# Depthwise convolution recast as an even/odd two-phase fast FIR over 1024-token blocks, with the unit-0 left operands kept in DRAM and elementwise work moved between VectorE and GpSimd

A Trainium2 kernel in Tile, reviewed for correctness before it was run.

## The reference

~~~python
import math
import jax, jax.numpy as jnp
from jax import lax
import numpy as np
D_MODEL = 1024
BATCH = 1
SEQ = 4096
DEPTH = 1
D_PLE = 256
D_MIX = D_MODEL
D_CONV = D_MIX // 2
D_SGU = D_MIX - D_CONV
CONV_GROUPS = 8
CONV_WIDTH = 31
N_SGU_HEADS = 8
SGU_HEAD_DIM = D_SGU // N_SGU_HEADS
CHUNK = 128
LN_EPS = 1e-5
ALPHA = (2 * DEPTH) ** 0.25
BETA = (8 * DEPTH) ** -0.25
D_IN = 3 * D_CONV + 3 * D_SGU
kernel_name = "hybrid_conformer_conv_chunked_sgu_deepnorm"
def _layer_norm(x, g, b):
    xf = x.astype(jnp.float32)
    mu = jnp.mean(xf, axis=-1, keepdims=True)
    var = jnp.mean(jnp.square(xf - mu), axis=-1, keepdims=True)
    y = (xf - mu) * lax.rsqrt(var + LN_EPS)
    return (y * g.astype(jnp.float32) + b.astype(jnp.float32)).astype(x.dtype)
def _causal_depthwise_conv(a, w, b):
    out = lax.conv_general_dilated(
        a, w[:, None, :].astype(a.dtype),
        window_strides=(1,),
        padding=[(CONV_WIDTH - 1, 0)],
        dimension_numbers=("NWC", "WIO", "NWC"),
        feature_group_count=a.shape[-1])
    return out + b
def _conformer_conv_branch(a_val, a_gate, a_z, conv_w, conv_b, ln_g, ln_b):
    a = a_val * jax.nn.sigmoid(a_gate)
    a = _causal_depthwise_conv(a, conv_w, conv_b)
    a = jax.nn.silu(_layer_norm(a, ln_g, ln_b))
    return a * jax.nn.silu(a_z)
def _chunked_sgu_branch(b_u, b_v, b_z, ln_g, ln_b, w_s, b_s):
    bsz, seq, _ = b_u.shape
    u = jax.nn.gelu(b_u, approximate=False)
    v = _layer_norm(jax.nn.gelu(b_v, approximate=False), ln_g, ln_b)
    vh = v.reshape(bsz, seq // CHUNK, CHUNK, N_SGU_HEADS, SGU_HEAD_DIM)
    mask = jnp.tril(jnp.ones((CHUNK, CHUNK), dtype=bool))
    w = jnp.where(mask[None], w_s, jnp.zeros((), w_s.dtype))
    sv = jnp.einsum("hts,bcshd->bcthd", w, vh)
    sv = sv + jnp.transpose(b_s)[None, None, :, :, None]
    sv = sv.reshape(bsz, seq, D_SGU)
    return (u * sv) * jax.nn.silu(b_z)
def setup_inputs(seed: int = 0) -> dict:
    key = jax.random.key(seed)
    ks = jax.random.split(key, 20)
    f32 = jnp.float32
    nrm = lambda k, shape, s: jax.random.normal(k, shape, f32) * s
    return {
        "x": nrm(ks[0], (BATCH, SEQ, D_MODEL), 1.0),
        "p": nrm(ks[1], (DEPTH, BATCH, SEQ, D_PLE), 1.0),
        "ln_emb_g": 1.0 + nrm(ks[2], (D_MODEL,), 0.02),
        "ln_emb_b": nrm(ks[3], (D_MODEL,), 0.02),
        "w_in": nrm(ks[4], (DEPTH, D_MODEL, D_IN), D_MODEL ** -0.5),
        "conv_w": nrm(ks[5], (DEPTH, CONV_WIDTH, D_CONV), CONV_WIDTH ** -0.5),
        "conv_b": nrm(ks[6], (DEPTH, D_CONV), 0.02),
        "conv_ln_g": 1.0 + nrm(ks[7], (DEPTH, D_CONV), 0.02),
        "conv_ln_b": nrm(ks[8], (DEPTH, D_CONV), 0.02),
        "sgu_ln_g": 1.0 + nrm(ks[9], (DEPTH, D_SGU), 0.02),
        "sgu_ln_b": nrm(ks[10], (DEPTH, D_SGU), 0.02),
        "w_s": nrm(ks[11], (DEPTH, N_SGU_HEADS, CHUNK, CHUNK), CHUNK ** -0.5),
        "b_s": 1.0 + nrm(ks[12], (DEPTH, N_SGU_HEADS, CHUNK), 0.02),
        "w_out": nrm(ks[13], (DEPTH, D_MIX, D_MODEL), BETA * D_MIX ** -0.5),
        "post_ln_g": 1.0 + nrm(ks[14], (DEPTH, D_MODEL), 0.02),
        "post_ln_b": nrm(ks[15], (DEPTH, D_MODEL), 0.02),
        "w_ple": nrm(ks[16], (DEPTH, D_PLE, D_MODEL), D_PLE ** -0.5),
        "w_ple_gate": nrm(ks[17], (DEPTH, D_MODEL, D_MODEL), D_MODEL ** -0.5),
        "b_ple_gate": nrm(ks[18], (DEPTH, D_MODEL), 0.02),
    }
def reference(x, p, ln_emb_g, ln_emb_b, w_in, conv_w, conv_b, conv_ln_g, conv_ln_b,
              sgu_ln_g, sgu_ln_b, w_s, b_s, w_out, post_ln_g, post_ln_b,
              w_ple, w_ple_gate, b_ple_gate):
    splits = [D_CONV, 2 * D_CONV, 3 * D_CONV, 3 * D_CONV + D_SGU, 3 * D_CONV + 2 * D_SGU]
    h = _layer_norm(x, ln_emb_g, ln_emb_b)
    for i in range(DEPTH):
        proj = jnp.einsum("bsd,de->bse", h, w_in[i])
        a_val, a_gate, a_z, b_u, b_v, b_z = jnp.split(proj, splits, axis=-1)
        y_a = _conformer_conv_branch(a_val, a_gate, a_z, conv_w[i], conv_b[i],
                                     conv_ln_g[i], conv_ln_b[i])
        y_b = _chunked_sgu_branch(b_u, b_v, b_z, sgu_ln_g[i], sgu_ln_b[i], w_s[i], b_s[i])
        y = jnp.concatenate([y_a, y_b], axis=-1)
        mix = jnp.einsum("bse,ed->bsd", y, w_out[i])
        h = _layer_norm(ALPHA * h + mix, post_ln_g[i], post_ln_b[i])
        pe = jnp.einsum("bsk,kd->bsd", p[i], w_ple[i])
        gate = jax.nn.sigmoid(jnp.einsum("bsd,de->bse", h, w_ple_gate[i]) + b_ple_gate[i])
        h = h + gate * pe
    return h
_first_inputs = setup_inputs
def setup_inputs(seed=0):
    import zlib
    import numpy as np
    out = dict(_first_inputs(seed))
    spreads = {}
    factors = {'ln_emb_g': 3.013,
     'ln_emb_b': 3.255,
     'conv_b': 8.0,
     'conv_ln_g': 8.0,
     'conv_ln_b': 8.0,
     'sgu_ln_g': 8.0,
     'sgu_ln_b': 8.0,
     'b_s': 8.0,
     'post_ln_g': 3.197,
     'post_ln_b': 3.19,
     'b_ple_gate': 8.0}
    for name, (base, spread) in spreads.items():
        noise = np.random.default_rng([zlib.crc32(name.encode()), seed]).standard_normal(out[name].shape)
        drawn = base * np.exp(spread * noise) if base else spread * noise
        out[name] = __import__('jax').numpy.asarray(drawn.astype(out[name].dtype))
    for name, factor in factors.items():
        out[name] = (out[name] * factor).astype(out[name].dtype)
    return out
_narrow_inputs = setup_inputs
def setup_inputs(seed=0):
    out = dict(_narrow_inputs(seed))
    wider = {'conv_ln_g': 11.63,
     'conv_ln_b': 12.0,
     'sgu_ln_g': 6.43,
     'sgu_ln_b': 6.14,
     'b_s': 4.39,
     'post_ln_g': 3.27,
     'post_ln_b': 3.26,
     'b_ple_gate': 9.54}
    for name, times in wider.items():
        mean = out[name].mean()
        out[name] = (mean + times * (out[name] - mean)).astype(out[name].dtype)
    return out
_drawn_inputs = setup_inputs
def setup_inputs(seed=0):
    import zlib
    import numpy as np
    out = dict(_drawn_inputs(seed))
    spreads = {}
    factors = {}
    for name, (base, spread) in spreads.items():
        noise = np.random.default_rng([zlib.crc32(name.encode()), seed]).standard_normal(out[name].shape)
        drawn = base * np.exp(spread * noise) if base else spread * noise
        out[name] = __import__('jax').numpy.asarray(drawn.astype(out[name].dtype))
    for name, factor in factors.items():
        out[name] = (out[name] * factor).astype(out[name].dtype)
    return out
~~~

## The kernel before

This version passed the check below.

~~~python
from contextlib import ExitStack
import concourse.bass as bass
import concourse.tile as tile
from concourse import mybir
from concourse.masks import make_identity
from concourse._compat import with_exitstack
F32 = mybir.dt.float32
F32R = mybir.dt.float32r
AF = mybir.ActivationFunctionType
ALU = mybir.AluOpType
ADD, SUB, MUL = ALU.add, ALU.subtract, ALU.mult
PSUM = bass.MemoryType.PSUM
DRAM = bass.MemoryType.DRAM
P = 128
S = 4096
D = 1024
KT = D // P
TB = 512
NB = S // TB
C = 512
CT = C // P
W31 = 31
HALO = W31 - 1
NH = 8
HD = C // NH
NP = S // (2 * P)
EPS = 1e-5
ALPHA = 2.0 ** 0.25
ORDER = (1, 5, 6, 3, 7, 2, 4)
ROW = {1: 0, 2: 1, 3: 2, 4: 3, 5: 4, 6: 5, 7: 6}
class Background:
    def __init__(self):
        self.items = []
    def add(self, gen):
        self.items.append(gen)
    def step(self, n):
        while n > 0 and self.items:
            try:
                next(self.items[0])
                n -= 1
            except StopIteration:
                self.items.pop(0)
    def drain(self):
        while self.items:
            self.step(1)
@with_exitstack
def hybrid_layer_kernel(
    ctx: ExitStack,
    tc: tile.TileContext,
    x: bass.AP,
    pT: bass.AP,
    wq: bass.AP,
    wp: bass.AP,
    ws: bass.AP,
    cw: bass.AP,
    cb: bass.AP,
    erow: bass.AP,
    srow: bass.AP,
    crow: bass.AP,
    prow: bass.AP,
    grow: bass.AP,
    bsv: bass.AP,
    out: bass.AP,
):
    nc = tc.nc
    dma = nc.sync.dma_start
    act = nc.scalar.activation
    tt = nc.vector.tensor_tensor
    ptt = nc.gpsimd.tensor_tensor
    stt = nc.vector.scalar_tensor_tensor
    ID = AF.Identity
    const = ctx.enter_context(tc.tile_pool(name="const", bufs=1))
    dram = ctx.enter_context(tc.tile_pool(name="dram", bufs=1, space=DRAM))
    pool = ctx.enter_context(tc.tile_pool(name="pool", bufs=1))
    psum = ctx.enter_context(tc.tile_pool(name="psum", bufs=1, space=PSUM))
    def wtile(name):
        return pool.tile([P, 4, C], F32R, tag="w", name=name, bufs=14)
    def big(shape, name, dt=F32):
        return pool.tile(shape, dt, tag="big", name=name, bufs=7)
    def atile(name):
        return pool.tile([P, 4, P], F32R, tag="a", name=name, bufs=14)
    def utile(shape, name, dt=F32):
        return pool.tile(shape, dt, tag="u", name=name, bufs=8)
    def pbank(tag, name, bufs=1):
        return psum.tile([P, C], F32, tag=tag, name=name, bufs=bufs)
    def sbank(name):
        return pbank("S", name, 2)
    def quad(t):
        return t.rearrange("p (k x) -> p k x", k=4)
    def flat(t):
        return t.rearrange("p k x -> p (k x)")
    ident = const.tile([P, P], F32, name="ident")
    make_identity(nc, ident)
    nhalf = const.tile([P, 2], F32, name="nhalf")
    nc.gpsimd.memset(nhalf, -0.5)
    cw_sb = const.tile([P, CT, W31], F32, name="cw_sb")
    cb_sb = const.tile([P, CT], F32, name="cb_sb")
    bs_sb = const.tile([P, NH], F32, name="bs_sb")
    hT = [dram.tile([2, P, D], F32, name=f"hT{p}") for p in range(NP)]
    zT = [dram.tile([2, P, D], F32, name=f"zT{p}") for p in range(NP)]
    qD = [dram.tile([P, 4, C], F32, name=f"qD{p}") for p in range(NP)]
    aD = [dram.tile([CT, P, TB], F32, name=f"aD{b}") for b in range(NB)]
    cD = [dram.tile([CT, P, TB], F32, name=f"cD{b}") for b in range(NB)]
    uD = [dram.tile([4, P, C], F32, name=f"uD{b}") for b in range(NB)]
    ybD = [dram.tile([2, P, C], F32, name=f"ybD{p}") for p in range(NP)]
    azD = [dram.tile([2, P, C], F32, name=f"azD{p}") for p in range(NP)]
    twD = [None] + [dram.tile([7, P, 4, C], F32, name=f"twD{u}") for u in range(1, 5)]
    def pair(t):
        return t.rearrange("j p d -> p j d")
    def moments(halves, mv):
        st = pool.tile([P, 2, 6], F32, tag="st", name="st", bufs=4)
        for i, h in enumerate(halves):
            nc.vector.bn_stats(st[:, i, :], h)
        nc.vector.bn_aggr(mv, st[:, 0 : len(halves), :])
    def mvtile(n):
        t = pool.tile([P, 2, 2], F32, tag="mv", name="mv", bufs=6)
        return t[:, 0:n, :]
    def scale_bias(mv):
        n = mv.shape[1]
        nb = pool.tile([P, 2], F32, tag="nb", name="nb", bufs=6)
        nc.gpsimd.tensor_scalar(mv[:, :, 1], mv[:, :, 1], EPS, None, op0=ADD)
        nc.gpsimd.tensor_tensor(mv[:, :, 1], mv[:, :, 1], nhalf[:, 0:n], op=ALU.pow)
        stt(nb[:, 0:n], mv[:, :, 0], -1.0, mv[:, :, 1], op0=MUL, op1=MUL)
        return nb
    def split_weight(stg, halves=(nc.vector, nc.gpsimd)):
        hi, lo = wtile("whi"), wtile("wlo")
        for c in range(2):
            cs = slice(2 * c, 2 * c + 2)
            act(hi[:, cs], stg[:, cs], ID)
            halves[c].tensor_tensor(lo[:, cs], stg[:, cs], hi[:, cs].bitcast(F32), op=SUB)
        return hi, lo
    def combos(u):
        for c in range(4):
            q = big([P, 4, C], "bq")
            for i in range(2):
                for j in range(2):
                    dma(q[:, 2 * i + j], wq[u, i, j][:, c])
            yield
            for n, k in ((1, 0), (2, 2), (3, 3)):
                dma(twD[u][ROW[n]][:, c], q[:, k])
            ptt(q[:, 0], q[:, 1], q[:, 0], op=SUB)
            dma(twD[u][ROW[5]][:, c], q[:, 0])
            yield
            ptt(q[:, 1], q[:, 3], q[:, 1], op=SUB)
            dma(twD[u][ROW[7]][:, c], q[:, 1])
            yield
            ptt(q[:, 3], q[:, 3], q[:, 0], op=SUB)
            dma(twD[u][ROW[6]][:, c], q[:, 3])
            yield
            ptt(q[:, 2], q[:, 2], q[:, 3], op=SUB)
            dma(twD[u][ROW[4]][:, c], q[:, 2])
            yield
    def first_operands(W):
        stg = {}
        for ij in ((0, 0), (0, 1), (1, 1), (1, 0)):
            stg[ij] = big([P, 4, C], "wst")
            for c in range(2):
                cs = slice(2 * c, 2 * c + 2)
                dma(stg[ij][:, cs], wq[0][ij][:, cs])
        b11, b12, b22, b21 = (stg[ij] for ij in ((0, 0), (0, 1), (1, 1), (1, 0)))
        def sub(dst, a, b):
            for c, eng in enumerate((nc.vector, nc.gpsimd)):
                cs = slice(2 * c, 2 * c + 2)
                eng.tensor_tensor(dst[:, cs], a[:, cs], b[:, cs], op=SUB)
        W[1] = split_weight(b11)
        sub(b11, b12, b11)
        W[5] = split_weight(b11)
        W[3] = split_weight(b22)
        sub(b12, b22, b12)
        sub(b22, b22, b11)
        W[6] = split_weight(b22)
        W[7] = split_weight(b12)
        W[2] = split_weight(b21)
        sub(b21, b21, b22)
        W[4] = split_weight(b21)
    def left(src, eng):
        hi, lo = atile("ahi"), atile("alo")
        act(hi, src, ID)
        eng.tensor_tensor(lo, src, hi.bitcast(F32), op=SUB)
        return hi, lo
    def left_operands(L, a11, a12, a21, a22):
        L[1] = left(a11, nc.gpsimd)
        yield
        s1 = utile([P, 4, P], "s1")
        tt(s1, a21, a22, op=ADD)
        L[5] = left(s1, nc.gpsimd)
        yield
        s2 = utile([P, 4, P], "s2")
        tt(s2, s1, a11, op=SUB)
        L[6] = left(s2, nc.gpsimd)
        yield
        s4 = utile([P, 4, P], "s4")
        tt(s4, a12, s2, op=SUB)
        L[3] = left(s4, nc.gpsimd)
        yield
        s3 = utile([P, 4, P], "s3")
        tt(s3, a11, a21, op=SUB)
        L[7] = left(s3, nc.gpsimd)
        yield
        L[2] = left(a12, nc.gpsimd)
        yield
        L[4] = left(a22, nc.gpsimd)
        yield
    def rows_left(L, rows, keep=None):
        zq = big([P, 4, C], "zq") if keep is not None else None
        def turn(n, j, half):
            tp = sbank("tp")
            for kk in range(4):
                k = 4 * half + kk
                nc.tensor.transpose(
                    out=tp[:, kk * P : (kk + 1) * P], in_=rows[:, j, k * P : (k + 1) * P],
                    identity=ident,
                )
            if keep is not None:
                act(zq[:, n], tp, ID)
            return quad(tp)
        t21 = turn(2, 1, 0)
        if keep is None:
            a21 = utile([P, 4, P], "a21")
            act(a21, t21, ID)
        else:
            a21 = quad(zq[:, 2])
        yield
        t22 = turn(3, 1, 1)
        s1 = utile([P, 4, P], "s1")
        tt(s1, t22, a21, op=ADD)
        L[5] = left(s1, nc.gpsimd)
        yield
        L[4] = left(t22, nc.vector)
        yield
        t11 = turn(0, 0, 0)
        L[1] = left(t11, nc.vector)
        yield
        s2 = utile([P, 4, P], "s2")
        tt(s2, s1, t11, op=SUB)
        L[6] = left(s2, nc.gpsimd)
        yield
        s3 = utile([P, 4, P], "s3")
        tt(s3, t11, a21, op=SUB)
        L[7] = left(s3, nc.gpsimd)
        yield
        t12 = turn(1, 0, 1)
        s4 = utile([P, 4, P], "s4")
        tt(s4, t12, s2, op=SUB)
        L[3] = left(s4, nc.gpsimd)
        yield
        L[2] = left(t12, nc.vector)
        if keep is not None:
            dma(keep, zq)
        yield
    def product(ps, n, L, W, start):
        ah, al = L[n]
        wh, wl = W[n]
        kw = dict(skip_group_check=True)
        for k in range(4):
            nc.tensor.matmul(ps, lhsT=ah[:, k, :], rhs=wh[:, k, :], start=start and k == 0, stop=False, **kw)
            nc.tensor.matmul(ps, lhsT=ah[:, k, :], rhs=wl[:, k, :], start=False, stop=False, **kw)
            nc.tensor.matmul(ps, lhsT=al[:, k, :], rhs=wh[:, k, :], start=False, stop=k == 3, **kw)
    def open_banks():
        z = atile("zero")
        nc.gpsimd.memset(z.bitcast(F32), 0.0)
        for tag in ("A", "D"):
            nc.tensor.matmul(pbank(tag, "seed"), lhsT=z[:, 0, :], rhs=flat(z), start=True, stop=True)
    def group(L, W, add, to12, to22, between, scale=None):
        def plus(dst, ps, i):
            if add is None:
                act(dst, ps, ID)
            elif scale is None:
                tt(dst, ps, add[i], op=ADD)
            else:
                stt(dst, add[i], scale, ps, op0=MUL, op1=ADD)
        pb = pbank("B", "pb")
        pe = pbank("E", "pe")
        product(pb, 1, L, W, True)
        product(pe, 5, L, W, True)
        pa = pbank("A", "pa")
        plus(pa, pb, 0)
        s5 = utile([P, C], "s5")
        plus(s5, pe, 3)
        between(0)
        product(pb, 6, L, W, False)
        u2 = utile([P, C], "u2")
        plus(u2, pb, 1)
        between(1)
        product(pe, 3, L, W, False)
        tt(to12, pe, u2, op=ADD)
        between(2)
        product(pb, 7, L, W, False)
        pd = pbank("D", "pd")
        plus(pd, pb, 2)
        tt(to22, pb, s5, op=ADD)
        between(3)
        product(pa, 2, L, W, False)
        between(4)
        product(pd, 4, L, W, False)
        between(5)
        return pa, pd
    def conv(b, u):
        cts = (2 * u, 2 * u + 1)
        aa = []
        for ct in cts:
            a = pool.tile([P, HALO + TB], F32, tag="ca", name="ca", bufs=4)
            if b == 0:
                nc.gpsimd.memset(a[:, 0:HALO], 0.0)
            else:
                dma(a[:, 0:HALO], aD[b - 1][ct][:, TB - HALO :])
            dma(a[:, HALO:], aD[b][ct])
            aa.append(a)
        accs = [pbank("acc", "acc", 2) for _ in cts]
        for t in range(W31):
            for ct, a, acc in zip(cts, aa, accs):
                w = cw_sb[:, ct, t : t + 1]
                src = a[:, t : t + TB]
                if t == 0:
                    nc.vector.tensor_scalar(acc, src, w, cb_sb[:, ct : ct + 1], op0=MUL, op1=ADD)
                else:
                    stt(src if t == W31 - 1 else acc, src, w, acc, op0=MUL, op1=ADD)
                yield
        for ct, a in zip(cts, aa):
            dma(cD[b][ct], a[:, HALO:])
        convolved.append((b, u))
    convolved = []
    bg = Background()
    bg_x = Background()
    bg_w = Background()
    bg_conv = Background()
    bg_post = Background()
    def load_operands(u, W):
        for n in ORDER:
            stg = big([P, 4, C], "wst")
            dma(stg, twD[u][ROW[n]])
            W[n] = split_weight(stg)
            yield
    def broadcast(src, n, name, tile_of=big):
        t = tile_of([P, n, src.shape[-1]], name)
        for i in range(n):
            dma(t[:, i], src[i : i + 1, :].partition_broadcast(P))
        return t
    def unit(u, L, W, next_left, next_first, body, quota, conv_quota):
        for p in range(NP):
            Lnext, Wnext = {}, {}
            last = p + 1 == NP
            if not last:
                bg.add(next_left(p + 1, Lnext))
            elif next_first is not None:
                bg.add(next_first(Lnext))
                bg_w.drain()
                bg_w.add(load_operands(u + 1, Wnext))
            def between(i):
                bg.step(quota)
                bg_post.step(2)
                bg_x.step(1)
                if last and u + 1 < 5:
                    bg_w.step(2 if i == 5 else 1)
                else:
                    bg_w.step(1)
                bg_conv.step(conv_quota)
            body(p, L, W, between)
            bg.drain()
            bg_x.drain()
            if last:
                bg_w.drain()
                W = Wnext
            L = Lnext
        return L, W
    X = {}
    def load_x(p):
        X[p] = big([P, 2, D], "xr")
        for j in range(2):
            dma(X[p][:, j], x[(2 * p + j) * P : (2 * p + j + 1) * P, :])
    def h_rows(p, eng):
        r = X[p]
        mv = mvtile(2)
        for j in (1, 0):
            moments([r[:, j, 0:C], r[:, j, C:]], mv[:, j, :])
        yield
        nb = scale_bias(mv)
        for j in (1, 0):
            act(r[:, j], r[:, j], ID, scale=mv[:, j, 1:2], bias=nb[:, j : j + 1])
            eng.tensor_tensor(r[:, j], r[:, j], eb[:, 0], op=MUL)
            eng.tensor_tensor(r[:, j], r[:, j], eb[:, 1], op=ADD)
            dma(hT[p][j], r[:, j])
            yield
    load_x(0)
    W = {}
    eb = broadcast(erow, 2, "eb")
    for _ in h_rows(0, nc.vector):
        pass
    open_banks()
    L = {}
    for _ in rows_left(L, X.pop(0), qD[0]):
        pass
    first_operands(W)
    dma(cw_sb, cw)
    dma(cb_sb, cb)
    dma(bs_sb, bsv)
    load_x(1)
    for _ in h_rows(1, nc.gpsimd):
        pass
    def left_a(p, L):
        return rows_left(L, X.pop(p), qD[p])
    def load_quads(p):
        t = big([P, 4, C], "zq")
        dma(t, qD[p])
        return t
    def left_q(p, L):
        zq = load_quads(p)
        yield
        yield from left_operands(L, *(quad(zq[:, n]) for n in range(4)))
    def a_out(p, c):
        for j in range(2):
            tp = sbank("ta")
            for ct in range(CT):
                nc.tensor.transpose(
                    out=tp[:, ct * P : (ct + 1) * P], in_=c[j][:, ct * P : (ct + 1) * P],
                    identity=ident,
                )
            at = utile([P, CT, P], "at")
            act(at, quad(tp), ID)
            t0 = (2 * (p % 2) + j) * P
            dma(aD[p // 2][:, :, t0 : t0 + P].rearrange("c p t -> p c t"), at)
            yield
    def body_a(p, L, W, between):
        if p + 2 < NP:
            load_x(p + 2)
            bg_x.add(h_rows(p + 2, nc.gpsimd))
        if p == 1:
            bg_w.add(combos(1))
        c12, c22 = utile([P, C], "c12"), utile([P, C], "c22")
        pa, pd = group(L, W, None, c12, c22, between)
        for ps, c in ((pa, c12), (pd, c22)):
            act(c, c, AF.Sigmoid)
            tt(c, ps, c, op=MUL)
        bg_post.drain()
        bg_post.add(a_out(p, (c12, c22)))
        if p % 2 == 1:
            b = p // 2
            if b > 0:
                bg_conv.add(conv(b - 1, 0))
                bg_conv.add(conv(b - 1, 1))
    L, W = unit(0, L, W, left_a, lambda L: left_q(0, L), body_a, 2, 2)
    bg_post.drain()
    for u in range(2):
        bg_conv.add(conv(NB - 1, u))
    sgb = [broadcast(srow[i : i + 1, :], 1, "sgb", utile) for i in range(2)]
    wsx = big([P, 2, NH, P], "wsx", F32R)
    wsf = big([P, NH, P], "wsf")
    dma(wsf, ws)
    nc.gpsimd.affine_select(
        out=wsf, in_=wsf, pattern=[[0, NH], [1, P]], compare_op=ALU.is_ge,
        fill=0.0, base=0, channel_multiplier=-1,
    )
    act(wsx[:, 0], wsf, ID)
    tt(wsx[:, 1], wsf, wsx[:, 0].bitcast(F32), op=SUB)
    V = {}
    def mix(b, g4, vh, vl):
        for hp in range(NH // 2):
            sp = sbank("sp").rearrange("p (i t d) -> p i t d", i=2, t=4)
            for i in range(2):
                h = 2 * hp + i
                hc = slice(h * HD, (h + 1) * HD)
                nc.tensor.matmul(sp[:, i], lhsT=wsx[:, 0, h], rhs=vh[:, :, hc], start=True, stop=False)
                nc.tensor.matmul(sp[:, i], lhsT=wsx[:, 0, h], rhs=vl[:, :, hc], start=False, stop=False)
                nc.tensor.matmul(sp[:, i], lhsT=wsx[:, 1, h], rhs=vh[:, :, hc], start=False, stop=True)
            for i in range(2):
                h = 2 * hp + i
                hc = slice(h * HD, (h + 1) * HD)
                stt(g4[:, :, hc], sp[:, i], bs_sb[:, h : h + 1], g4[:, :, hc], op0=ADD, op1=MUL)
            yield
        dma(pair(uD[b]), g4)
    def body_b(p, L, W, between):
        if p == 1:
            bg_w.add(combos(2))
        if p % 2 == 0:
            V["h"], V["l"] = big([P, 4, C], "vh", F32R), big([P, 4, C], "vl", F32R)
        c12, c22 = utile([P, C], "v1"), utile([P, C], "v2")
        def norm_v(j, v):
            i = 2 * (p % 2) + j
            act(v, v, AF.Gelu)
            mv = mvtile(1)
            moments([v], mv[:, 0, :])
            nb = scale_bias(mv)
            act(v, v, ID, scale=mv[:, 0, 1:2], bias=nb[:, 0:1])
            ptt(v, v, sgb[0][:, 0], op=MUL)
            ptt(v, v, sgb[1][:, 0], op=ADD)
            act(V["h"][:, i], v, ID)
            ptt(V["l"][:, i], v, V["h"][:, i].bitcast(F32), op=SUB)
        def between_b(i):
            if i == 2:
                norm_v(0, c12)
            elif i == 3:
                norm_v(1, c22)
            between(i)
        pa, pd = group(L, W, None, c12, c22, between_b)
        bg_post.drain()
        if p % 2 == 0:
            V["g"] = big([P, 4, C], "g4")
        for j, ps in ((0, pa), (1, pd)):
            act(V["g"][:, 2 * (p % 2) + j], ps, AF.Gelu)
        if p % 2 == 1:
            bg_post.add(mix(p // 2, V["g"], V["h"], V["l"]))
    L, W = unit(1, L, W, left_q, lambda L: left_q(0, L), body_b, 2, 3)
    bg_post.drain()
    def body_c(p, L, W, between):
        if p == 1:
            bg_w.add(combos(3))
        us = big([P, 2, C], "us")
        dma(us, pair(uD[p // 2][2 * (p % 2) : 2 * (p % 2) + 2]))
        az = big([P, 2, C], "az")
        pa, pd = group(L, W, None, az[:, 0], az[:, 1], between)
        act(az, az, AF.Silu)
        dma(pair(azD[p]), az)
        for j, ps in ((0, pa), (1, pd)):
            zz = utile([P, C], "zz")
            act(zz, ps, AF.Silu)
            ptt(us[:, j], us[:, j], zz, op=MUL)
        dma(pair(ybD[p]), us)
    Y, CZ, H = {}, {}, {}
    def load_y(p):
        b, q = p // 2, p % 2
        while (b, 1) not in convolved:
            bg_conv.step(1)
        cz = big([P, 2, 2, C], "cz")
        dma(
            cz[:, 0].rearrange("p a (c t) -> p (a c) t", c=2),
            cD[b][:, :, 256 * q : 256 * q + 256].rearrange("c p t -> p c t"),
        )
        dma(cz[:, 1], pair(azD[p]))
        CZ[p] = cz
        Y[p] = big([P, 2, D], "y")
        dma(Y[p][:, :, C:], pair(ybD[p]))
    def y_rows(p):
        load_y(p)
        yield
        cz, y = CZ.pop(p), Y[p]
        cc = cz[:, 0].rearrange("p a (c t) -> p (a c) t", c=2)
        for j in (1, 0):
            tp = sbank("tc")
            for ct in range(CT):
                nc.tensor.transpose(
                    out=tp[:, ct * P : (ct + 1) * P], in_=cc[:, ct, j * P : (j + 1) * P],
                    identity=ident,
                )
            mv = mvtile(1)
            moments([tp], mv[:, 0, :])
            nb = scale_bias(mv)
            ya = y[:, j, 0:C]
            act(ya, tp, ID, scale=mv[:, 0, 1:2], bias=nb[:, 0:1])
            yield
            ptt(ya, ya, cgb[0][:, 0], op=MUL)
            ptt(ya, ya, cgb[1][:, 0], op=ADD)
            act(ya, ya, AF.Silu)
            ptt(ya, ya, cz[:, 1, j], op=MUL)
            yield
    def left_y(p, L):
        return rows_left(L, Y.pop(p))
    def load_h(p):
        H[p] = big([P, 2, D], "hr")
        dma(H[p], pair(hT[p]))
    def first_y(L):
        for _ in y_rows(0):
            yield
        yield from left_y(0, L)
        load_h(0)
    cgb = []
    def first_y_(L):
        for i in range(2):
            cgb.append(broadcast(crow[i : i + 1, :], 1, "cgb", utile))
        yield from first_y(L)
    L, W = unit(2, L, W, left_q, first_y_, body_c, 2, 4)
    for _ in y_rows(1):
        pass
    def body_d(p, L, W, between):
        if p == 1:
            bg_w.add(combos(4))
        h = H.pop(p)
        if p + 1 < NP:
            load_h(p + 1)
        if p + 2 < NP:
            bg_x.add(y_rows(p + 2))
        z = big([P, 2, D], "z")
        pa, pd = group(
            L, W, [h[:, 0, 0:C], h[:, 0, C:], h[:, 1, 0:C], h[:, 1, C:]],
            z[:, 0, C:], z[:, 1, C:], between, scale=ALPHA,
        )
        for j, ps in ((0, pa), (1, pd)):
            mv = mvtile(1)
            moments([ps, z[:, j, C:]], mv[:, 0, :])
            nb = scale_bias(mv)
            for dst, src in ((z[:, j, 0:C], ps), (z[:, j, C:], z[:, j, C:])):
                act(dst, src, ID, scale=mv[:, 0, 1:2], bias=nb[:, 0:1])
            dma(zT[p][j], z[:, j])
    Z = {}
    def load_z(p):
        Z[p] = big([P, 2, D], "zr")
        dma(Z[p], pair(zT[p]))
    def z_rows(p):
        load_z(p)
        yield
        for j in (1, 0):
            ptt(Z[p][:, j], Z[p][:, j], pb_[0][:, 0], op=MUL)
            ptt(Z[p][:, j], Z[p][:, j], pb_[0][:, 1], op=ADD)
            yield
    pb_ = []
    def first_z(L):
        pb_.append(broadcast(prow, 2, "prow"))
        yield from z_rows(0)
        yield from rows_left(L, Z[0])
    L, W = unit(3, L, W, left_y, first_z, body_d, 2, 2)
    wp_hi, wp_lo = big([P, 2, D], "wph", F32R), big([P, 2, D], "wpl", F32R)
    wps = big([P, 2, D], "wps")
    dma(wps, wp.rearrange("k p e -> p k e"))
    for k in range(2):
        act(wp_hi[:, k], wps[:, k], ID)
        tt(wp_lo[:, k], wps[:, k], wp_hi[:, k].bitcast(F32), op=SUB)
    gb = broadcast(grow, 1, "gb")[:, 0]
    for _ in z_rows(1):
        pass
    def left_z(p, L):
        return rows_left(L, Z[p])
    def body_e(p, L, W, between):
        rows = Z.pop(p)
        if p + 2 < NP:
            bg_x.add(z_rows(p + 2))
        pf = utile([P, 2, 256], "pf")
        dma(pf, pT[p])
        ph, pl = utile([P, 2, 256], "ph", F32R), utile([P, 2, 256], "pl", F32R)
        act(ph, pf, ID)
        tt(pl, pf, ph.bitcast(F32), op=SUB)
        c12, c22 = utile([P, C], "c12"), utile([P, C], "c22")
        def gate(j, half, src):
            cs = slice(half * C, (half + 1) * C)
            sg = src if half else utile([P, C], "sg")
            act(sg, src, AF.Sigmoid)
            pp = sbank("pp")
            ts = slice(j * P, (j + 1) * P)
            for k in range(2):
                for l, r in ((ph, wp_hi), (ph, wp_lo), (pl, wp_hi)):
                    nc.tensor.matmul(
                        pp, lhsT=l[:, k, ts], rhs=r[:, k, cs],
                        start=k == 0 and l is ph and r is wp_hi, stop=k == 1 and l is pl,
                    )
            tt(sg, pp, sg, op=MUL)
            tt(rows[:, j, cs], rows[:, j, cs], sg, op=ADD)
            dma(out[2 * p + j][:, cs], rows[:, j, cs])
        def between_e(i):
            if i == 3:
                gate(0, 1, c12)
            elif i == 4:
                gate(1, 1, c22)
            between(i)
        pa, pd = group(L, W, [gb[:, 0:C], gb[:, C:]] * 2, c12, c22, between_e)
        gate(0, 0, pa)
        gate(1, 0, pd)
    unit(4, L, W, left_z, None, body_e, 2, 0)
_OUT = (S // P, P, D)
def kernel(**inputs):
    import numpy as np
    import concourse.bacc as _bacc
    import concourse.tile as _tile
    from concourse import mybir as _mybir
    from concourse.bass_utils import run_bass_kernel_spmd as _run
    g = {k: np.asarray(v) for k, v in inputs.items()}
    w_in = g["w_in"][0]
    def cols(*offsets):
        return np.concatenate([w_in[:, o * C : (o + 1) * C] for o in offsets], axis=1)
    def quarters(w):
        return w.reshape(2, 4, P, 2, C).transpose(0, 3, 2, 1, 4)
    def per_part(v, n):
        return v.reshape(n, P).T
    units = [cols(0, 1), cols(3, 4), cols(5, 2), g["w_out"][0], g["w_ple_gate"][0]]
    arrays = {
        "x": g["x"].reshape(S, D),
        "pT": g["p"].reshape(NP, 256, 2, P).transpose(0, 3, 2, 1),
        "wq": np.stack([quarters(w) for w in units]),
        "wp": g["w_ple"][0].reshape(2, P, D),
        "ws": g["w_s"][0].transpose(2, 0, 1),
        "cw": g["conv_w"][0].T.reshape(CT, P, W31).transpose(1, 0, 2),
        "cb": per_part(g["conv_b"][0], CT),
        "erow": np.stack([g["ln_emb_g"], g["ln_emb_b"]]),
        "srow": np.stack([g["sgu_ln_g"][0], g["sgu_ln_b"][0]]),
        "crow": np.stack([g["conv_ln_g"][0], g["conv_ln_b"][0]]),
        "prow": np.stack([g["post_ln_g"][0], g["post_ln_b"][0]]),
        "grow": g["b_ple_gate"][:1],
        "bsv": g["b_s"][0].T,
    }
    nc = _bacc.Bacc(
        "TRN2", target_bir_lowering=False, num_devices=1, dynamic_dma_scratch_size=512
    )
    feed, args = {}, []
    for name, a in arrays.items():
        a = np.ascontiguousarray(a)
        feed[f"in_{name}"] = a
        args.append(
            nc.dram_tensor(f"in_{name}", a.shape, _mybir.dt.from_np(a.dtype), kind="ExternalInput").ap()
        )
    args.append(nc.dram_tensor("out_0", _OUT, _mybir.dt.float32, kind="ExternalOutput").ap())
    with _tile.TileContext(nc, schedule_with_timeline_sim=True) as tc:
        hybrid_layer_kernel(tc, *args)
    r = _run(nc, [feed], core_ids=[0])
    return r.results[0]["out_0"].reshape(1, S, D)
~~~

## The change

The 31-tap convolution is the long VectorE chain, so it is split into even and odd samples. A shared sum with taps `w[2k]+w[2k+1]` then serves both phases, and 47 passes of 512 columns cover 1024 tokens where 62 were needed. The seven Strassen left operands of the embedding rows are written to DRAM once and reloaded by `left_kept`, which saves recomputing the sums in units 1 and 2. The freed VectorE time takes over weight splitting and the small layer-norm arithmetic from GpSimd.

~~~diff
--- before.py
+++ after.py
@@ -19,9 +19,12 @@
 NB = S // TB
 C = 512
 CT = C // P
 W31 = 31
-HALO = W31 - 1
+NE = 16
+SB = 1024
+NS = S // SB
+HALO = NE - 1
 NH = 8
 HD = C // NH
 NP = S // (2 * P)
 EPS = 1e-5
@@ -90,18 +93,17 @@
     def flat(t):
         return t.rearrange("p k x -> p (k x)")
     ident = const.tile([P, P], F32, name="ident")
     make_identity(nc, ident)
-    nhalf = const.tile([P, 2], F32, name="nhalf")
-    nc.gpsimd.memset(nhalf, -0.5)
     cw_sb = const.tile([P, CT, W31], F32, name="cw_sb")
+    cs_sb = const.tile([P, CT, NE], F32, name="cs_sb")
     cb_sb = const.tile([P, CT], F32, name="cb_sb")
     bs_sb = const.tile([P, NH], F32, name="bs_sb")
     hT = [dram.tile([2, P, D], F32, name=f"hT{p}") for p in range(NP)]
     zT = [dram.tile([2, P, D], F32, name=f"zT{p}") for p in range(NP)]
-    qD = [dram.tile([P, 4, C], F32, name=f"qD{p}") for p in range(NP)]
-    aD = [dram.tile([CT, P, TB], F32, name=f"aD{b}") for b in range(NB)]
-    cD = [dram.tile([CT, P, TB], F32, name=f"cD{b}") for b in range(NB)]
+    qD = [dram.tile([P, 7, C], F32, name=f"qD{p}") for p in range(NP)]
+    aD = [dram.tile([CT, P, 2, SB // 2], F32, name=f"aD{b}") for b in range(NS)]
+    cD = [dram.tile([CT, P, 2, SB // 2], F32, name=f"cD{b}") for b in range(NS)]
     uD = [dram.tile([4, P, C], F32, name=f"uD{b}") for b in range(NB)]
     ybD = [dram.tile([2, P, C], F32, name=f"ybD{p}") for p in range(NP)]
     azD = [dram.tile([2, P, C], F32, name=f"azD{p}") for p in range(NP)]
     twD = [None] + [dram.tile([7, P, 4, C], F32, name=f"twD{u}") for u in range(1, 5)]
@@ -117,18 +119,20 @@
         return t[:, 0:n, :]
     def scale_bias(mv):
         n = mv.shape[1]
         nb = pool.tile([P, 2], F32, tag="nb", name="nb", bufs=6)
-        nc.gpsimd.tensor_scalar(mv[:, :, 1], mv[:, :, 1], EPS, None, op0=ADD)
-        nc.gpsimd.tensor_tensor(mv[:, :, 1], mv[:, :, 1], nhalf[:, 0:n], op=ALU.pow)
-        stt(nb[:, 0:n], mv[:, :, 0], -1.0, mv[:, :, 1], op0=MUL, op1=MUL)
+        nc.vector.tensor_scalar(mv[:, :, 1], mv[:, :, 1], EPS, -0.5, op0=ADD, op1=ALU.pow)
+        for j in range(n):
+            nc.vector.tensor_scalar(
+                nb[:, j : j + 1], mv[:, j, 0:1], mv[:, j, 1:2], -1.0, op0=MUL, op1=MUL
+            )
         return nb
-    def split_weight(stg, halves=(nc.vector, nc.gpsimd)):
+    def split_weight(stg):
         hi, lo = wtile("whi"), wtile("wlo")
         for c in range(2):
             cs = slice(2 * c, 2 * c + 2)
             act(hi[:, cs], stg[:, cs], ID)
-            halves[c].tensor_tensor(lo[:, cs], stg[:, cs], hi[:, cs].bitcast(F32), op=SUB)
+            tt(lo[:, cs], stg[:, cs], hi[:, cs].bitcast(F32), op=SUB)
         return hi, lo
     def combos(u):
         for c in range(4):
             q = big([P, 4, C], "bq")
@@ -158,11 +162,11 @@
                 cs = slice(2 * c, 2 * c + 2)
                 dma(stg[ij][:, cs], wq[0][ij][:, cs])
         b11, b12, b22, b21 = (stg[ij] for ij in ((0, 0), (0, 1), (1, 1), (1, 0)))
         def sub(dst, a, b):
-            for c, eng in enumerate((nc.vector, nc.gpsimd)):
+            for c in range(2):
                 cs = slice(2 * c, 2 * c + 2)
-                eng.tensor_tensor(dst[:, cs], a[:, cs], b[:, cs], op=SUB)
+                tt(dst[:, cs], a[:, cs], b[:, cs], op=SUB)
         W[1] = split_weight(b11)
         sub(b11, b12, b11)
         W[5] = split_weight(b11)
         W[3] = split_weight(b22)
@@ -177,33 +181,21 @@
         hi, lo = atile("ahi"), atile("alo")
         act(hi, src, ID)
         eng.tensor_tensor(lo, src, hi.bitcast(F32), op=SUB)
         return hi, lo
-    def left_operands(L, a11, a12, a21, a22):
-        L[1] = left(a11, nc.gpsimd)
-        yield
-        s1 = utile([P, 4, P], "s1")
-        tt(s1, a21, a22, op=ADD)
-        L[5] = left(s1, nc.gpsimd)
-        yield
-        s2 = utile([P, 4, P], "s2")
-        tt(s2, s1, a11, op=SUB)
-        L[6] = left(s2, nc.gpsimd)
-        yield
-        s4 = utile([P, 4, P], "s4")
-        tt(s4, a12, s2, op=SUB)
-        L[3] = left(s4, nc.gpsimd)
-        yield
-        s3 = utile([P, 4, P], "s3")
-        tt(s3, a11, a21, op=SUB)
-        L[7] = left(s3, nc.gpsimd)
-        yield
-        L[2] = left(a12, nc.gpsimd)
-        yield
-        L[4] = left(a22, nc.gpsimd)
-        yield
+    def left_kept(p, L):
+        qa, qb = big([P, 4, C], "qa"), big([P, 3, C], "qb")
+        dma(qa, qD[p][:, 0:4])
+        dma(qb, qD[p][:, 4:7])
+        yield
+        for i, n in enumerate(ORDER):
+            L[n] = left(quad((qa[:, i] if i < 4 else qb[:, i - 4])), nc.gpsimd)
+            yield
     def rows_left(L, rows, keep=None):
         zq = big([P, 4, C], "zq") if keep is not None else None
+        def put(n, src):
+            if keep is not None:
+                dma(keep[:, ORDER.index(n)], flat(src))
         def turn(n, j, half):
             tp = sbank("tp")
             for kk in range(4):
                 k = 4 * half + kk
@@ -223,8 +215,9 @@
         yield
         t22 = turn(3, 1, 1)
         s1 = utile([P, 4, P], "s1")
         tt(s1, t22, a21, op=ADD)
+        put(5, s1)
         L[5] = left(s1, nc.gpsimd)
         yield
         L[4] = left(t22, nc.vector)
         yield
@@ -232,22 +225,26 @@
         L[1] = left(t11, nc.vector)
         yield
         s2 = utile([P, 4, P], "s2")
         tt(s2, s1, t11, op=SUB)
+        put(6, s2)
         L[6] = left(s2, nc.gpsimd)
         yield
         s3 = utile([P, 4, P], "s3")
         tt(s3, t11, a21, op=SUB)
+        put(7, s3)
         L[7] = left(s3, nc.gpsimd)
         yield
         t12 = turn(1, 0, 1)
         s4 = utile([P, 4, P], "s4")
         tt(s4, t12, s2, op=SUB)
+        put(3, s4)
         L[3] = left(s4, nc.gpsimd)
         yield
         L[2] = left(t12, nc.vector)
         if keep is not None:
-            dma(keep, zq)
+            for n, i in ((1, 0), (2, 1), (4, 3)):
+                put(n, quad(zq[:, i]))
         yield
     def product(ps, n, L, W, start):
         ah, al = L[n]
         wh, wl = W[n]
@@ -294,32 +291,43 @@
         between(4)
         product(pd, 4, L, W, False)
         between(5)
         return pa, pd
-    def conv(b, u):
-        cts = (2 * u, 2 * u + 1)
-        aa = []
-        for ct in cts:
-            a = pool.tile([P, HALO + TB], F32, tag="ca", name="ca", bufs=4)
-            if b == 0:
-                nc.gpsimd.memset(a[:, 0:HALO], 0.0)
+    def conv(b, ct):
+        n = SB // 2
+        ca = pool.tile([P, 2, HALO + n], F32, tag="ca", name="ca", bufs=2)
+        zy = pool.tile([P, HALO - 1 + n], F32, tag="zy", name="zy", bufs=2)
+        if b == 0:
+            nc.gpsimd.memset(ca[:, :, 0:HALO], 0.0)
+        else:
+            dma(ca[:, :, 0:HALO], aD[b - 1][ct][:, :, n - HALO :])
+        dma(ca[:, :, HALO:], aD[b][ct])
+        e, o = ca[:, 0], ca[:, 1]
+        ptt(zy, e[:, 1:], o[:, 0 : HALO - 1 + n], op=SUB)
+        ptt(e, e, o, op=SUB)
+        even, odd = (pbank("acc", "acc", 2) for _ in range(2))
+        for k in range(NE):
+            w, src = cs_sb[:, ct, k : k + 1], o[:, k : k + n]
+            if k == 0:
+                nc.vector.tensor_scalar(even, src, w, cb_sb[:, ct : ct + 1], op0=MUL, op1=ADD)
             else:
-                dma(a[:, 0:HALO], aD[b - 1][ct][:, TB - HALO :])
-            dma(a[:, HALO:], aD[b][ct])
-            aa.append(a)
-        accs = [pbank("acc", "acc", 2) for _ in cts]
-        for t in range(W31):
-            for ct, a, acc in zip(cts, aa, accs):
-                w = cw_sb[:, ct, t : t + 1]
-                src = a[:, t : t + TB]
-                if t == 0:
-                    nc.vector.tensor_scalar(acc, src, w, cb_sb[:, ct : ct + 1], op0=MUL, op1=ADD)
-                else:
-                    stt(src if t == W31 - 1 else acc, src, w, acc, op0=MUL, op1=ADD)
+                stt(even, src, w, even, op0=MUL, op1=ADD)
+            yield
+        for k in range(NE):
+            if k < NE - 1:
+                src = zy[:, k : k + n]
+                dst = src if k == NE - 2 else odd
+                stt(dst, src, cw_sb[:, ct, 2 * k + 1 : 2 * k + 2], odd if k else even, op0=MUL, op1=ADD)
                 yield
-        for ct, a in zip(cts, aa):
-            dma(cD[b][ct], a[:, HALO:])
-        convolved.append((b, u))
+            src = e[:, k : k + n]
+            stt(
+                src if k == NE - 1 else even, src, cw_sb[:, ct, 2 * k : 2 * k + 1], even,
+                op0=MUL, op1=ADD,
+            )
+            yield
+        dma(cD[b][ct][:, 0], e[:, HALO:])
+        dma(cD[b][ct][:, 1], zy[:, HALO - 1 :])
+        convolved.append((b, ct))
     convolved = []
     bg = Background()
     bg_x = Background()
     bg_w = Background()
@@ -391,58 +399,52 @@
     for _ in rows_left(L, X.pop(0), qD[0]):
         pass
     first_operands(W)
     dma(cw_sb, cw)
+    nc.vector.tensor_copy(cs_sb, cw_sb[:, :, 0::2])
+    tt(cs_sb[:, :, 0 : NE - 1], cs_sb[:, :, 0 : NE - 1], cw_sb[:, :, 1::2], op=ADD)
     dma(cb_sb, cb)
     dma(bs_sb, bsv)
     load_x(1)
-    for _ in h_rows(1, nc.gpsimd):
+    for _ in h_rows(1, nc.vector):
         pass
     def left_a(p, L):
         return rows_left(L, X.pop(p), qD[p])
-    def load_quads(p):
-        t = big([P, 4, C], "zq")
-        dma(t, qD[p])
-        return t
-    def left_q(p, L):
-        zq = load_quads(p)
-        yield
-        yield from left_operands(L, *(quad(zq[:, n]) for n in range(4)))
     def a_out(p, c):
+        at = big([P, CT, 2, P], "at")
         for j in range(2):
             tp = sbank("ta")
             for ct in range(CT):
                 nc.tensor.transpose(
                     out=tp[:, ct * P : (ct + 1) * P], in_=c[j][:, ct * P : (ct + 1) * P],
                     identity=ident,
                 )
-            at = utile([P, CT, P], "at")
-            act(at, quad(tp), ID)
-            t0 = (2 * (p % 2) + j) * P
-            dma(aD[p // 2][:, :, t0 : t0 + P].rearrange("c p t -> p c t"), at)
-            yield
+            act(
+                at[:, :, :, j * 64 : (j + 1) * 64],
+                tp.rearrange("p (c m h) -> p c h m", c=CT, h=2), ID,
+            )
+            yield
+        t0 = (p % 4) * P
+        for ct in range(CT):
+            dma(aD[p // 4][ct][:, :, t0 : t0 + P], at[:, ct])
+        if p % 4 == 3:
+            for ct in range(CT):
+                bg_conv.add(conv(p // 4, ct))
     def body_a(p, L, W, between):
         if p + 2 < NP:
             load_x(p + 2)
             bg_x.add(h_rows(p + 2, nc.gpsimd))
-        if p == 1:
+        if p == 3:
             bg_w.add(combos(1))
         c12, c22 = utile([P, C], "c12"), utile([P, C], "c22")
         pa, pd = group(L, W, None, c12, c22, between)
         for ps, c in ((pa, c12), (pd, c22)):
             act(c, c, AF.Sigmoid)
             tt(c, ps, c, op=MUL)
         bg_post.drain()
         bg_post.add(a_out(p, (c12, c22)))
-        if p % 2 == 1:
-            b = p // 2
-            if b > 0:
-                bg_conv.add(conv(b - 1, 0))
-                bg_conv.add(conv(b - 1, 1))
-    L, W = unit(0, L, W, left_a, lambda L: left_q(0, L), body_a, 2, 2)
+    L, W = unit(0, L, W, left_a, lambda L: left_kept(0, L), body_a, 2, 2)
     bg_post.drain()
-    for u in range(2):
-        bg_conv.add(conv(NB - 1, u))
     sgb = [broadcast(srow[i : i + 1, :], 1, "sgb", utile) for i in range(2)]
     wsx = big([P, 2, NH, P], "wsx", F32R)
     wsf = big([P, NH, P], "wsf")
     dma(wsf, ws)
@@ -498,9 +500,9 @@
         for j, ps in ((0, pa), (1, pd)):
             act(V["g"][:, 2 * (p % 2) + j], ps, AF.Gelu)
         if p % 2 == 1:
             bg_post.add(mix(p // 2, V["g"], V["h"], V["l"]))
-    L, W = unit(1, L, W, left_q, lambda L: left_q(0, L), body_b, 2, 3)
+    L, W = unit(1, L, W, left_kept, lambda L: left_kept(0, L), body_b, 2, 3)
     bg_post.drain()
     def body_c(p, L, W, between):
         if p == 1:
             bg_w.add(combos(3))
@@ -516,30 +518,30 @@
             ptt(us[:, j], us[:, j], zz, op=MUL)
         dma(pair(ybD[p]), us)
     Y, CZ, H = {}, {}, {}
     def load_y(p):
-        b, q = p // 2, p % 2
-        while (b, 1) not in convolved:
+        b, q = p // 4, p % 4
+        while (b, CT - 1) not in convolved:
             bg_conv.step(1)
         cz = big([P, 2, 2, C], "cz")
-        dma(
-            cz[:, 0].rearrange("p a (c t) -> p (a c) t", c=2),
-            cD[b][:, :, 256 * q : 256 * q + 256].rearrange("c p t -> p c t"),
-        )
+        cc = flat(cz[:, 0]).rearrange("p (c h m) -> p c h m", c=CT, h=2)
+        for ct in range(CT):
+            dma(cc[:, ct], cD[b][ct][:, :, P * q : P * (q + 1)])
         dma(cz[:, 1], pair(azD[p]))
         CZ[p] = cz
         Y[p] = big([P, 2, D], "y")
         dma(Y[p][:, :, C:], pair(ybD[p]))
     def y_rows(p):
         load_y(p)
         yield
         cz, y = CZ.pop(p), Y[p]
-        cc = cz[:, 0].rearrange("p a (c t) -> p (a c) t", c=2)
+        cc = flat(cz[:, 0]).rearrange("p (c h m) -> p c h m", c=CT, h=2)
         for j in (1, 0):
             tp = sbank("tc")
             for ct in range(CT):
                 nc.tensor.transpose(
-                    out=tp[:, ct * P : (ct + 1) * P], in_=cc[:, ct, j * P : (j + 1) * P],
+                    out=tp[:, ct * P : (ct + 1) * P],
+                    in_=cc[:, ct, :, j * 64 : (j + 1) * 64].rearrange("p h m -> p m h"),
                     identity=ident,
                 )
             mv = mvtile(1)
             moments([tp], mv[:, 0, :])
@@ -566,9 +568,9 @@
     def first_y_(L):
         for i in range(2):
             cgb.append(broadcast(crow[i : i + 1, :], 1, "cgb", utile))
         yield from first_y(L)
-    L, W = unit(2, L, W, left_q, first_y_, body_c, 2, 4)
+    L, W = unit(2, L, W, left_kept, first_y_, body_c, 2, 3)
     for _ in y_rows(1):
         pass
     def body_d(p, L, W, between):
         if p == 1:
~~~

## The check

The check is the build for the chip, then a run in the instruction-level simulator with its race detector on. The run must end, and the outputs must be finite and agree with the reference within bounds. The ways it can end:

A. it passes
B. a data race: two accesses to the same memory (SBUF, PSUM or DRAM) that nothing orders, a PSUM bank conflict among them
C. a semaphore race: a wait that different increments can meet, or an increment or clear that is not ordered with a wait and can change what the wait sees
D. deadlock or hang: instructions wait on each other for ever, whether the build finds the cycle, the simulator stops, or the run times out
E. NaN or inf turns up in an output or on the way
F. wrong values: finite, but they differ from the reference by more than the check allows
G. a read of memory that was never written or still holds another tile's data, or an access out of bounds
H. the build refuses the kernel: no space, an operand or instruction that the hardware rules do not allow, or a check of the builder such as low-precision accumulation
I. the chip stops the program with an error

## The review, before the run

**SBUF capacity (the place that deserves the least trust).** All SBUF pools are opened on `ctx` and live to the end, and every tag holds `bufs` slots of its largest tile. The bytes per partition therefore add up.
- `w`: 14 × 4·512·4 = 114688.
- `big`: 7 × 8192 = 57344. Among its largest tiles are still `[P, 4, C]`, `wsx` and `cz`.
- `a`: 14 × 2048 = 28672.
- `u`: 8 × 2048 = 16384.
- These four tags come to 217088, and the diff touches none of their counts.

Before the change, `ca` was 4 × 542·4 = 8672. The constants were about 1.1 KB, and `st`, `mv` and `nb` about 0.6 KB with padding. The total was about 227500.

The Trainium skill's SBUF page gives trn2 224 KiB active per partition, which is 229376. The kernel already cuts the DMA scratch with `dynamic_dma_scratch_size=512`, leaving 228864 if that figure is bytes per partition. The old version had little more than 1 KB to spare.

After the change, `ca = pool.tile([P, 2, HALO + n], ..., bufs=2)` is 2 × 2·527·4 = 8432. The new tag `zy = pool.tile([P, HALO - 1 + n], ..., bufs=2)` adds 2 × 526·4 = 4208. Together they take 12640.

217088 + 12640 = 229728, already above 229376 before any constant, statistics tile or scratch is counted. With `ident`, `cw_sb`, the new `cs_sb` (256 bytes) and the small tags, the total is about 231.7 KB. Removing `nhalf` returns almost nothing. No other `bufs` is lowered, so the pool does not fit.

**FIR algebra.** `o[:, k:k+n]` is o[m-15+k] and `zy[:, k:k+n]` is e[m-14+k]-o[m-15+k]. Even output = S + Σw[2k](e-o), and odd output = S + Σw[2k+1]·zy. `cs_sb` has 16 entries, the last being w[30] alone. At k=0 `odd` reads `even` before `even` is updated. The bias enters once, through S. The final in-place passes land on `e[:, 15:]` and `zy[:, 14:]`, which are exactly the slices stored. Correct.

**Bounds and halo.** The largest `zy` slice ends at 14+512 = 526 and the largest `e` slice at 527, both equal to the allocation. Block 0 zeroes the halo of both phases. Later blocks load the last 15 samples per phase.

**Layout.** `a_out` maps token 2m+h to `[c, h, j*64+m]`, with `t0 = (p % 4) * P`, giving 4·128 = 512 per phase. `load_y` reads the same positions back, and the `p h m -> p m h` view restores token order. The transpose now takes a two-free-dimension `in_`. That is a small builder risk.

**Ordering.** `conv(p // 4, ct)` is queued only after the `aD` stores of that block are traced. `load_y` steps until `(b, CT - 1)` is in `convolved`, and `bg_conv` runs generators one at a time. Tile orders the DRAM tiles' writes and reads.

**PSUM.** A, D, B and E take one bank each, S two and acc two, which is eight. `even` and `odd` use the two acc slots, one convolution at a time. Each VectorE instruction has at most one PSUM tensor input.

**`big` slots.** Unit 1 peaks at `wsx`, `vh`, `vl`, `g4`, `qa`, `qb` and `bq`, exactly 7. The old `mix` reads of `vh` and `vl` are traced in between(0) and between(1). The new `vh` is first written at i == 2. This is tight, but no cycle was found.

**Kept operands.** `put` stores n = 5, 6, 7, 3 from the sums and 1, 2, 4 from `zq[:, 0]`, `zq[:, 1]` and `zq[:, 3]`. All seven `ORDER` rows of `qD` are written before `left_kept` reads them.

**Numerics.** `pow` with -0.5 on var+EPS stays finite. The even/odd subtraction costs only a few fp32 roundings.

Chances: A 6%, B 1%, C 0.5%, D 3%, E 0.5%, F 2%, G 1%, H 85.5%, I 0.5%.

Forecast: H

## The result

The version was refused by the build.

~~~text
AssertionError: matmul: the stationary operand (lhsT) lowers to [[2048, 128], [1, 64], [128, 2]], which must be a [K, M] pattern with exactly one free dimension (got 3 dims including the partition dim); slice or rearrange lhsT so its free dims merge (the compiler back end: "RHS AP can only have one free dimension")
  line 42, in step: next(self.items[0])
  line 571, in first_y_: yield from first_y(L)
  line 563, in first_y: for _ in y_rows(0):
  line 541, in y_rows: nc.tensor.transpose(
~~~

## The repair

A later version passed the same check. Against the failing version:

~~~diff
--- before.py
+++ after.py
@@ -83,7 +83,7 @@
     def atile(name):
         return pool.tile([P, 4, P], F32R, tag="a", name=name, bufs=14)
     def utile(shape, name, dt=F32):
-        return pool.tile(shape, dt, tag="u", name=name, bufs=8)
+        return pool.tile(shape, dt, tag="u", name=name, bufs=7)
     def pbank(tag, name, bufs=1):
         return psum.tile([P, C], F32, tag=tag, name=name, bufs=bufs)
     def sbank(name):
@@ -94,6 +94,8 @@
         return t.rearrange("p k x -> p (k x)")
     ident = const.tile([P, P], F32, name="ident")
     make_identity(nc, ident)
+    nhalf = const.tile([P, 2], F32, name="nhalf")
+    nc.gpsimd.memset(nhalf, -0.5)
     cw_sb = const.tile([P, CT, W31], F32, name="cw_sb")
     cs_sb = const.tile([P, CT, NE], F32, name="cs_sb")
     cb_sb = const.tile([P, CT], F32, name="cb_sb")
@@ -102,7 +104,7 @@
     zT = [dram.tile([2, P, D], F32, name=f"zT{p}") for p in range(NP)]
     qD = [dram.tile([P, 7, C], F32, name=f"qD{p}") for p in range(NP)]
     aD = [dram.tile([CT, P, 2, SB // 2], F32, name=f"aD{b}") for b in range(NS)]
-    cD = [dram.tile([CT, P, 2, SB // 2], F32, name=f"cD{b}") for b in range(NS)]
+    cD = [dram.tile([CT, P, SB // P, 2, P // 2], F32, name=f"cD{b}") for b in range(NS)]
     uD = [dram.tile([4, P, C], F32, name=f"uD{b}") for b in range(NB)]
     ybD = [dram.tile([2, P, C], F32, name=f"ybD{p}") for p in range(NP)]
     azD = [dram.tile([2, P, C], F32, name=f"azD{p}") for p in range(NP)]
@@ -120,9 +122,10 @@
     def scale_bias(mv):
         n = mv.shape[1]
         nb = pool.tile([P, 2], F32, tag="nb", name="nb", bufs=6)
-        nc.vector.tensor_scalar(mv[:, :, 1], mv[:, :, 1], EPS, -0.5, op0=ADD, op1=ALU.pow)
+        nc.vector.tensor_scalar(mv[:, :, 1], mv[:, :, 1], EPS, None, op0=ADD)
+        ptt(mv[:, :, 1], mv[:, :, 1], nhalf[:, 0:n], op=ALU.pow)
         for j in range(n):
-            nc.vector.tensor_scalar(
+            nc.gpsimd.tensor_scalar(
                 nb[:, j : j + 1], mv[:, j, 0:1], mv[:, j, 1:2], -1.0, op0=MUL, op1=MUL
             )
         return nb
@@ -295,7 +298,7 @@
     def conv(b, ct):
         n = SB // 2
         ca = pool.tile([P, 2, HALO + n], F32, tag="ca", name="ca", bufs=2)
-        zy = pool.tile([P, HALO - 1 + n], F32, tag="zy", name="zy", bufs=2)
+        zy = pool.tile([P, HALO - 1 + n], F32, tag="zy", name="zy", bufs=1)
         if b == 0:
             nc.gpsimd.memset(ca[:, :, 0:HALO], 0.0)
         else:
@@ -324,8 +327,8 @@
                 op0=MUL, op1=ADD,
             )
             yield
-        dma(cD[b][ct][:, 0], e[:, HALO:])
-        dma(cD[b][ct][:, 1], zy[:, HALO - 1 :])
+        for h, src in ((0, e[:, HALO:]), (1, zy[:, HALO - 1 :])):
+            dma(cD[b][ct][:, :, h], src.rearrange("p (t m) -> p t m", m=P // 2))
         convolved.append((b, ct))
     convolved = []
     bg = Background()
@@ -420,7 +423,7 @@
                 )
             act(
                 at[:, :, :, j * 64 : (j + 1) * 64],
-                tp.rearrange("p (c m h) -> p c h m", c=CT, h=2), ID,
+                tp.rearrange("p (c h m) -> p c h m", c=CT, h=2), ID,
             )
             yield
         t0 = (p % 4) * P
@@ -448,10 +451,12 @@
     wsx = big([P, 2, NH, P], "wsx", F32R)
     wsf = big([P, NH, P], "wsf")
     dma(wsf, ws)
-    nc.gpsimd.affine_select(
-        out=wsf, in_=wsf, pattern=[[0, NH], [1, P]], compare_op=ALU.is_ge,
-        fill=0.0, base=0, channel_multiplier=-1,
-    )
+    for h in range(2):
+        half = wsf[64 * h : 64 * (h + 1)].rearrange("p n (i m) -> p n i m", i=2)
+        nc.gpsimd.affine_select(
+            out=half, in_=half, pattern=[[0, NH], [1, 2], [2, 64]], compare_op=ALU.is_ge,
+            fill=0.0, base=-h, channel_multiplier=-2,
+        )
     act(wsx[:, 0], wsf, ID)
     tt(wsx[:, 1], wsf, wsx[:, 0].bitcast(F32), op=SUB)
     V = {}
@@ -523,9 +528,10 @@
         while (b, CT - 1) not in convolved:
             bg_conv.step(1)
         cz = big([P, 2, 2, C], "cz")
-        cc = flat(cz[:, 0]).rearrange("p (c h m) -> p c h m", c=CT, h=2)
-        for ct in range(CT):
-            dma(cc[:, ct], cD[b][ct][:, :, P * q : P * (q + 1)])
+        dma(
+            flat(cz[:, 0]).rearrange("p (c x) -> p c x", c=CT),
+            cD[b][:, :, 2 * q : 2 * q + 2].rearrange("c p j h m -> p c (j h m)"),
+        )
         dma(cz[:, 1], pair(azD[p]))
         CZ[p] = cz
         Y[p] = big([P, 2, D], "y")
@@ -534,13 +540,13 @@
         load_y(p)
         yield
         cz, y = CZ.pop(p), Y[p]
-        cc = flat(cz[:, 0]).rearrange("p (c h m) -> p c h m", c=CT, h=2)
+        cc = flat(cz[:, 0]).rearrange("p (c j x) -> p c j x", c=CT, j=2)
         for j in (1, 0):
             tp = sbank("tc")
             for ct in range(CT):
                 nc.tensor.transpose(
                     out=tp[:, ct * P : (ct + 1) * P],
-                    in_=cc[:, ct, :, j * 64 : (j + 1) * 64].rearrange("p h m -> p m h"),
+                    in_=cc[:, ct, j],
                     identity=ident,
                 )
             mv = mvtile(1)
@@ -670,13 +676,17 @@
         return w.reshape(2, 4, P, 2, C).transpose(0, 3, 2, 1, 4)
     def per_part(v, n):
         return v.reshape(n, P).T
+    def even_first(v, n):
+        k = v.shape[n] // P
+        s = v.shape[:n] + (k, P // 2, 2) + v.shape[n + 1 :]
+        return v.reshape(s).swapaxes(n + 1, n + 2).reshape(v.shape)
     units = [cols(0, 1), cols(3, 4), cols(5, 2), g["w_out"][0], g["w_ple_gate"][0]]
     arrays = {
-        "x": g["x"].reshape(S, D),
-        "pT": g["p"].reshape(NP, 256, 2, P).transpose(0, 3, 2, 1),
+        "x": even_first(g["x"].reshape(S, D), 0),
+        "pT": even_first(g["p"].reshape(S, 2 * P), 0).reshape(NP, 256, 2, P).transpose(0, 3, 2, 1),
         "wq": np.stack([quarters(w) for w in units]),
         "wp": g["w_ple"][0].reshape(2, P, D),
-        "ws": g["w_s"][0].transpose(2, 0, 1),
+        "ws": even_first(even_first(g["w_s"][0].transpose(2, 0, 1), 0), 2),
         "cw": g["conv_w"][0].T.reshape(CT, P, W31).transpose(1, 0, 2),
         "cb": per_part(g["conv_b"][0], CT),
         "erow": np.stack([g["ln_emb_g"], g["ln_emb_b"]]),
@@ -684,7 +694,7 @@
         "crow": np.stack([g["conv_ln_g"][0], g["conv_ln_b"][0]]),
         "prow": np.stack([g["post_ln_g"][0], g["post_ln_b"][0]]),
         "grow": g["b_ple_gate"][:1],
-        "bsv": g["b_s"][0].T,
+        "bsv": even_first(g["b_s"][0].T, 0),
     }
     nc = _bacc.Bacc(
         "TRN2", target_bir_lowering=False, num_devices=1, dynamic_dma_scratch_size=512
@@ -700,4 +710,5 @@
     with _tile.TileContext(nc, schedule_with_timeline_sim=True) as tc:
         hybrid_layer_kernel(tc, *args)
     r = _run(nc, [feed], core_ids=[0])
-    return r.results[0]["out_0"].reshape(1, S, D)
+    o = r.results[0]["out_0"].reshape(S // P, 2, P // 2, D)
+    return o.swapaxes(1, 2).reshape(1, S, D)
~~~

## Which parts matter

Each of these was run through the same check:

- only the part of the repair at lines 298 to 423 (from `zy = pool.tile([P, HALO - 1 + n], F32, tag="zy", name="zy", bufs=2)`) of the failing version: was refused by the build ("AssertionError: in_.size() = 65536, out.size() = 256 in_.shape = (128, 8, 64), out.shape = (128, 2) /   line 277, in group: between(0) /   line 365, in between: bg_conv.step(conv_quota)")
- only the part of the repair at lines 451 to 528 (from `nc.gpsimd.affine_select(`) of the failing version: was refused by the build ("ValueError: Input dims and shape must have the same length. input_dims = [["c"], ["p"], ["j"], ["h"], ["m"]], input_shape = [4, 128, 2, 512] /   line 574, in first_y_: yield from first_y(L) /   line 566, in first_y: for _ in y_rows(0):")
- only the part of the repair at lines 537 to 543 (from `cc = flat(cz[:, 0]).rearrange("p (c h m) -> p c h m", c=CT, h=2)`) of the failing version: was refused by the build ("ValueError: Not enough space for pool "pool" with 225 kb per partition, max_allocated=0 in MemoryType.SB. There was 222.03125 kb per partition left /   Pool allocated at kernel.py:77 /   line 701, in kernel: hybrid_layer_kernel(tc, *args)")
- the repair without its part at lines 105 to 125 (from `cD = [dram.tile([CT, P, 2, SB // 2], F32, name=f"cD{b}") for b in rang`) of the failing version: was refused by the build ("AssertionError: in_.size() = 65536, out.size() = 256 in_.shape = (128, 8, 64), out.shape = (128, 2) /   line 279, in group: between(0) /   line 367, in between: bg_conv.step(conv_quota)")
- the repair without its part at lines 298 to 423 (from `zy = pool.tile([P, HALO - 1 + n], F32, tag="zy", name="zy", bufs=2)`) of the failing version: was refused by the build ("AssertionError: in_.size() = 65536, out.size() = 16384 in_.shape = (128, 512), out.shape = (128, 2, 64) /   line 280, in group: between(0) /   line 368, in between: bg_conv.step(conv_quota)")
- the repair without its part at lines 451 to 528 (from `nc.gpsimd.affine_select(`) of the failing version: was refused by the build ("IndexError: slice (Some(0), Some(128), None) for dimension 2 is out of range [0, 2] for [128, 8, 2, 64] /   line 574, in first_y_: yield from first_y(L) /   line 566, in first_y: for _ in y_rows(0):")

## Why

**The fault.** `y_rows` asks the PE for a transpose of a gathered operand:

`in_=cc[:, ct, :, j * 64 : (j + 1) * 64].rearrange("p h m -> p m h"),`

A transpose is a matmul with the data as the stationary operand. The build allows that operand exactly one free dimension.

`cz` is `[P, 2, 2, C]`, so one partition row is 2·2·512 = 2048 elements. In `cc` (`p c h m`), `m` steps by 1 and `h` by 128. Slicing 64 of `m` and putting `h` innermost gives `[[2048, 128], [1, 64], [128, 2]]`, the pattern in the message. Steps 1 × 64 and 128 × 2 do not merge. The order `h m` would not merge either, because `h` steps by 128 over runs of 64.

All these transposes have the same strides, so the first one traced is refused: `y_rows(0)`, `j` = 1, `ct` = 0. `first_y_` reaches it as background work of unit 2's last pair.

**A second fault behind it.** With only the `y_rows` part of the repair (lines 537 to 543), the matmul message is gone. The build then stops with `Not enough space for pool "pool" with 225 kb per partition`, against 222.03125 kb left.

Rounding each tile up to 32 bytes reproduces that figure:
- `w`, `big`, `a` and `u`: 217088.
- `ca`: 2 × 4224 = 8448.
- `zy`: 2 × 2112 = 4224.
- `st`, `mv` and `nb`: 256 + 192 + 192 = 640.

The sum is 230400 bytes, or 225 KiB. The overrun is 3040 bytes. Apart from the line where the pool was opened, this message names only the call of `hybrid_layer_kernel`, while the matmul is refused as it is traced. That fits the matmul message coming first.

**What cures the operand.** `in_=cc[:, ct, j]` reads one run of 128. For that run to hold the right 128 tokens, `cD` becomes `[CT, P, SB // P, 2, P // 2]`, `conv` stores each phase in runs of 64, and `load_y` copies whole 128-token groups.

These lines depend on one another. The store part alone, the load part alone, and the repair without the `cD`, store or load part were each refused with shape or slice errors. The `y_rows` lines alone would pair `j` with all evens or all odds of 256 tokens, which is wrong data (not run, since space stopped that build).

Rows now leave the transpose even-first within each 128. The rest keeps the order consistent: `even_first` on `x`, `pT`, `ws` and `bsv`, the two-half `affine_select`, `p (c h m)` in `a_out`, and the `swapaxes` on the output. This moves the interleaving to the host, so it is a cure and does not merely silence the check.

**What cures the space.** `utile` going from 8 to 7 slots frees 2048 bytes, and `zy` going from 2 to 1 frees 2112. Together they exceed 3040, or 3072 with `nhalf` back. By arithmetic neither alone is enough. No run isolates either.

**Unrelated.** `nhalf` and the `scale_bias` changes have no part in either refusal. The VectorE `pow` was traced without objection in the failing version. Its values and speed are not settled by any run.

## On a chip

Neither fault would reach a chip: the message quotes the compiler back end's own rule, "RHS AP can only have one free dimension". The space fault has a physical limit behind it: the Trainium skill's SBUF page gives 224 KiB active per partition on trn2, with nothing backing the addresses above, and this pool alone needs 225 KiB.

## The review in hindsight

The letter is right, and the SBUF count is a real fault. The run with only the `y_rows` lines changed reports it, and 231.7 KB agrees with pool plus constants. It was not the first refusal, though.

The first refusal was on the page and was waved through: "The transpose now takes a two-free-dimension `in_`. That is a small builder risk." The review had just found the token order right, and never asked which matmul operand `in_` becomes or what that operand may look like.

The code gave a strong hint. Every other transpose, such as `in_=c[j][:, ct * P : (ct + 1) * P]` in `a_out`, reads one run of 128. The interleaving in `a_out` is left to the ScalarE copy out of PSUM. Writing the strides of the new view, 1 × 64 and 128 × 2, would have shown that they cannot collapse into one.

The review also did not ask which check the build meets first.

## What to carry to other kernels

When a layout change puts a rearranged view into a PE transpose or an `lhsT`, write out its steps and counts. Outside the DoubleRow modes, the stationary operand must merge to a single free dimension, so put the reordering in the store, the load, the copy out of PSUM or the host arrays.
A new pool tag costs its slots times its padded tile size, so add all tags again whenever one is introduced. A build can hold two independent refusals, and removing the first may only uncover the next.
